# Splitting the feed-forward transpose exchange into half-steps on the sync queue, and re-spacing the high/low splits of its result on the scalar and vector engines

A Trainium2 kernel in raw Bass, reviewed for correctness before it was run.

## The reference

~~~python
import jax, jax.numpy as jnp
from jax import lax
import numpy as np
D_MODEL = 1024
BATCH = 1
SEQ = 256
DEPTH = 2
HEAD_DIM = 64
MOBA_HEADS = 8
SWA_HEADS = 8
SWA_KV_HEADS = 2
MOBA_WIDTH = MOBA_HEADS * HEAD_DIM
SWA_WIDTH = SWA_HEADS * HEAD_DIM
SWA_KV_WIDTH = SWA_KV_HEADS * HEAD_DIM
MIX_WIDTH = MOBA_WIDTH + SWA_WIDTH
IN_WIDTH = 3 * MOBA_WIDTH + SWA_WIDTH + 2 * SWA_KV_WIDTH
MOBA_BLOCK = 256
MOBA_TOPK = 3
MOBA_Q_CHUNK = 32
SWA_WINDOW = 128
D_FF = -(-8 * D_MODEL // (3 * 256)) * 256
ROPE_THETA = 10000.0
EPS = 1e-6
NEG_INF = -1e30
SPLIT_OFFSETS = [MOBA_WIDTH, 2 * MOBA_WIDTH, 3 * MOBA_WIDTH,
                 3 * MOBA_WIDTH + SWA_WIDTH, 3 * MOBA_WIDTH + SWA_WIDTH + SWA_KV_WIDTH]
kernel_name = "hymba_moba_swa_sink_sandwich_trunk"
def rms_norm(x, g):
    xf = x.astype(jnp.float32)
    y = xf * lax.rsqrt(jnp.mean(xf * xf, axis=-1, keepdims=True) + EPS)
    return (y * g.astype(jnp.float32)).astype(x.dtype)
def rope_tables(seq):
    inv = 1.0 / (ROPE_THETA ** (jnp.arange(0, HEAD_DIM, 2, dtype=jnp.float32) / HEAD_DIM))
    ang = jnp.arange(seq, dtype=jnp.float32)[:, None] * inv[None, :]
    return jnp.cos(ang), jnp.sin(ang)
def apply_rope(x, cos, sin):
    x1, x2 = jnp.split(x.astype(jnp.float32), 2, axis=-1)
    c = cos[None, :, None, :]
    s = sin[None, :, None, :]
    return jnp.concatenate([x1 * c - x2 * s, x2 * c + x1 * s], axis=-1).astype(x.dtype)
def moba_attention(q, k, v):
    b, s, h, d = q.shape
    nb = -(-s // MOBA_BLOCK)
    pad = nb * MOBA_BLOCK - s
    scale = d ** -0.5
    qh = jnp.transpose(q, (0, 2, 1, 3))
    def to_blocks(a):
        a = jnp.pad(jnp.transpose(a, (0, 2, 1, 3)), ((0, 0), (0, 0), (0, pad), (0, 0)))
        return a.reshape(b, h, nb, MOBA_BLOCK, d)
    kb, vb = to_blocks(k), to_blocks(v)
    k_mean = jnp.mean(kb.astype(jnp.float32), axis=3)
    q_blk = jnp.arange(s) // MOBA_BLOCK
    gate = jnp.einsum('bhtd,bhnd->bhtn', qh.astype(jnp.float32), k_mean)
    fully_past = jnp.arange(nb)[None, :] < q_blk[:, None]
    gate = jnp.where(fully_past, gate, -jnp.inf)
    n_sel = min(MOBA_TOPK, nb)
    _, sel = lax.top_k(gate, n_sel)
    nc = s // MOBA_Q_CHUNK
    def to_chunks(a):
        a = a.reshape(a.shape[:2] + (nc, MOBA_Q_CHUNK) + a.shape[3:])
        return jnp.moveaxis(a, 2, 0)
    bi = jnp.arange(b)[:, None, None, None]
    hi = jnp.arange(h)[None, :, None, None]
    def chunk_fn(args):
        qc, selc, ci = args
        t = ci * MOBA_Q_CHUNK + jnp.arange(MOBA_Q_CHUNK)
        blk = t[0] // MOBA_BLOCK
        ks = kb[bi, hi, selc]
        vs = vb[bi, hi, selc]
        valid = jnp.arange(n_sel) < blk
        lp = jnp.einsum('bhcd,bhcjkd->bhcjk', qc, ks,
                        preferred_element_type=jnp.float32) * scale
        lp = jnp.where(valid[None, None, None, :, None], lp, NEG_INF)
        lp = lp.reshape(b, h, MOBA_Q_CHUNK, n_sel * MOBA_BLOCK)
        k_own = lax.dynamic_index_in_dim(kb, blk, axis=2, keepdims=False)
        v_own = lax.dynamic_index_in_dim(vb, blk, axis=2, keepdims=False)
        lo = jnp.einsum('bhcd,bhkd->bhck', qc, k_own,
                        preferred_element_type=jnp.float32) * scale
        kpos = blk * MOBA_BLOCK + jnp.arange(MOBA_BLOCK)
        lo = jnp.where(kpos[None, :] <= t[:, None], lo, NEG_INF)
        p = jax.nn.softmax(jnp.concatenate([lp, lo], axis=-1), axis=-1)
        pp = p[..., :n_sel * MOBA_BLOCK].reshape(b, h, MOBA_Q_CHUNK, n_sel, MOBA_BLOCK)
        po = p[..., n_sel * MOBA_BLOCK:]
        return (jnp.einsum('bhcjk,bhcjkd->bhcd', pp.astype(v.dtype), vs)
                + jnp.einsum('bhck,bhkd->bhcd', po.astype(v.dtype), v_own))
    o = lax.map(chunk_fn, (to_chunks(qh), to_chunks(sel), jnp.arange(nc)))
    o = jnp.moveaxis(o, 0, 2).reshape(b, h, s, d)
    return jnp.transpose(o, (0, 2, 1, 3))
def swa_sink_attention(q, k, v, sinks):
    b, s, hq, d = q.shape
    hkv = k.shape[2]
    g = hq // hkv
    w = SWA_WINDOW
    nblk = s // w
    scale = d ** -0.5
    qb = q.reshape(b, nblk, w, hkv, g, d)
    def band(a):
        ab = a.reshape(b, nblk, w, hkv, d)
        prev = jnp.pad(ab, ((0, 0), (1, 0), (0, 0), (0, 0), (0, 0)))[:, :-1]
        return jnp.concatenate([prev, ab], axis=2)
    kb, vb = band(k), band(v)
    logits = jnp.einsum('bnqhgd,bnphd->bhgnqp', qb, kb,
                        preferred_element_type=jnp.float32) * scale
    qpos = jnp.arange(nblk)[:, None, None] * w + jnp.arange(w)[None, :, None]
    kpos = jnp.arange(nblk)[:, None, None] * w - w + jnp.arange(2 * w)[None, None, :]
    diff = qpos - kpos
    mask = (diff >= 0) & (diff < w) & (kpos >= 0)
    logits = jnp.where(mask, logits, NEG_INF)
    sink = jnp.broadcast_to(sinks.astype(jnp.float32).reshape(hkv, g)[None, :, :, None, None, None],
                            logits.shape[:-1] + (1,))
    p = jax.nn.softmax(jnp.concatenate([logits, sink], axis=-1), axis=-1)[..., :-1]
    o = jnp.einsum('bhgnqp,bnphd->bnqhgd', p.astype(v.dtype), vb)
    return o.reshape(b, s, hq, d)
def hybrid_layer(x, cos, sin, w_in, b_in, w_out, g_attn_pre, g_attn_post, g_moba_out,
                 g_swa_out, sinks, g_ffn_pre, g_ffn_post, w_gate, w_up, w_down):
    b, s, _ = x.shape
    h = rms_norm(x, g_attn_pre)
    proj = jnp.einsum('bsd,de->bse', h, w_in) + b_in
    mq, mk, mv, sq, sk, sv = jnp.split(proj, SPLIT_OFFSETS, axis=-1)
    mq = apply_rope(mq.reshape(b, s, MOBA_HEADS, HEAD_DIM), cos, sin)
    mk = apply_rope(mk.reshape(b, s, MOBA_HEADS, HEAD_DIM), cos, sin)
    mv = mv.reshape(b, s, MOBA_HEADS, HEAD_DIM)
    sq = apply_rope(sq.reshape(b, s, SWA_HEADS, HEAD_DIM), cos, sin)
    sk = apply_rope(sk.reshape(b, s, SWA_KV_HEADS, HEAD_DIM), cos, sin)
    sv = sv.reshape(b, s, SWA_KV_HEADS, HEAD_DIM)
    mo = rms_norm(moba_attention(mq, mk, mv).reshape(b, s, MOBA_WIDTH), g_moba_out)
    so = rms_norm(swa_sink_attention(sq, sk, sv, sinks).reshape(b, s, SWA_WIDTH), g_swa_out)
    mix = jnp.concatenate([mo, so], axis=-1)
    x = x + rms_norm(jnp.einsum('bse,ed->bsd', mix, w_out), g_attn_post)
    h = rms_norm(x, g_ffn_pre)
    f = jax.nn.silu(jnp.einsum('bsd,df->bsf', h, w_gate)) * jnp.einsum('bsd,df->bsf', h, w_up)
    x = x + rms_norm(jnp.einsum('bsf,fd->bsd', f, w_down), g_ffn_post)
    return x
def setup_inputs(seed: int = 0) -> dict:
    key = jax.random.key(seed)
    ks = jax.random.split(key, 16)
    f32 = jnp.float32
    def nrm(k, shape, scale):
        return jax.random.normal(k, shape, f32) * scale
    def gain(k, width):
        return 1.0 + 0.05 * jax.random.normal(k, (DEPTH, width), f32)
    return {
        "x": jax.random.normal(ks[0], (BATCH, SEQ, D_MODEL), f32),
        "w_in": nrm(ks[1], (DEPTH, D_MODEL, IN_WIDTH), D_MODEL ** -0.5),
        "b_in": nrm(ks[2], (DEPTH, IN_WIDTH), 0.02),
        "w_out": nrm(ks[3], (DEPTH, MIX_WIDTH, D_MODEL), MIX_WIDTH ** -0.5),
        "g_attn_pre": gain(ks[4], D_MODEL),
        "g_attn_post": gain(ks[5], D_MODEL),
        "g_moba_out": gain(ks[6], MOBA_WIDTH),
        "g_swa_out": gain(ks[7], SWA_WIDTH),
        "attn_sinks": nrm(ks[8], (DEPTH, SWA_HEADS), 0.5),
        "g_ffn_pre": gain(ks[9], D_MODEL),
        "g_ffn_post": gain(ks[10], D_MODEL),
        "w_gate": nrm(ks[11], (DEPTH, D_MODEL, D_FF), D_MODEL ** -0.5),
        "w_up": nrm(ks[12], (DEPTH, D_MODEL, D_FF), D_MODEL ** -0.5),
        "w_down": nrm(ks[13], (DEPTH, D_FF, D_MODEL), D_FF ** -0.5),
    }
def reference(x, w_in, b_in, w_out, g_attn_pre, g_attn_post, g_moba_out, g_swa_out,
              attn_sinks, g_ffn_pre, g_ffn_post, w_gate, w_up, w_down):
    cos, sin = rope_tables(x.shape[1])
    for i in range(DEPTH):
        x = hybrid_layer(x, cos, sin, w_in[i], b_in[i], w_out[i], g_attn_pre[i], g_attn_post[i],
                         g_moba_out[i], g_swa_out[i], attn_sinks[i], g_ffn_pre[i], g_ffn_post[i],
                         w_gate[i], w_up[i], w_down[i])
    return x
_drawn_inputs = setup_inputs
def setup_inputs(seed=0):
    import zlib
    import numpy as np
    out = dict(_drawn_inputs(seed))
    spreads = {}
    factors = {'attn_sinks': 3.348}
    for name, (base, spread) in spreads.items():
        noise = np.random.default_rng([zlib.crc32(name.encode()), seed]).standard_normal(out[name].shape)
        drawn = base * np.exp(spread * noise) if base else spread * noise
        out[name] = __import__('jax').numpy.asarray(drawn.astype(out[name].dtype))
    for name, factor in factors.items():
        out[name] = (out[name] * factor).astype(out[name].dtype)
    return out
~~~

## The kernel before

This version passed the check below.

Parts that the change does not touch are left out, as marked.

~~~python
from contextlib import ExitStack
import concourse.bass as bass
from concourse import mybir
F32 = mybir.dt.float32
F32R = mybir.dt.float32r
BF16 = mybir.dt.bfloat16
ACT = mybir.ActivationFunctionType
ALU = mybir.AluOpType
AX = mybir.AxisListType
P = 128
D = 1024
T = 2
SEQ = P * T
HEAD = 64
HEADS = 8
GROUP = HEADS * HEAD
KV = 2 * HEAD
IN = 4 * GROUP + 2 * KV
FF = 2816
BANK = 512
SCALE = HEAD ** -0.5
EPS = 1e-6
NEG = -1e30
MOBA, SWA = 0, 1
BLOCK = 2048
BLOCKS = [("in", 0, 8, 3 * GROUP + GROUP, 256)]
for col in (3 * GROUP, GROUP, 0, 2 * GROUP):
    BLOCKS += [("in", k, 4, col, BANK) for k in (0, 4)]
FIRST_OUT = len(BLOCKS)
BLOCKS += [("out", k, 4, col, BANK) for k in (4, 0) for col in (0, BANK)]
FIRST_FFN = len(BLOCKS)
FFN_CHUNKS = -(-FF // BANK)
# ... lines 33 to 35 left out
FIRST_DOWN = len(BLOCKS)
KF = FF // P
KF_OWN = 20
BLOCKS += [("down", k, 2, 0, D) for k in range(0, KF, 2)]
NB = len(BLOCKS)
PROJ_COLS = [(4 * GROUP, 256), (3 * GROUP, BANK), (GROUP, BANK), (0, BANK), (2 * GROUP, BANK)]
RAW = 3
SLOTS = 4
SKIP_AT = 38
def slot(b, slots=SLOTS):
    return b % slots if b < SKIP_AT else (b - NB) % slots
def before(b, slots=SLOTS):
    c = b - 1
    while slot(c % NB, slots) != slot(b, slots):
        c -= 1
    return c
def freed_by(b):
    needs = [max(before(x) for x in range(c + 1)) for c in range(NB)]
    return [c for c in range(NB) if needs[c] == b]
def completes(b, t):
# ... lines 56 to 63 left out
ROUNDS = [(0, (0, 1, 2, 3)), (1, (0, 1)), (1, (2, 3))]
class Order:
# ... lines 66 to 70 left out
    def tick(self, name):
        assert self.names[self.said % self.n] == name, (self.names[self.said % self.n], name)
        self.said += 1
    def before(self, L, name):
        return L * self.n + self.at[name]
    def done(self, L, name):
        return L * self.n + self.at[name] + 1
HOLDS = [[] for _ in range(8)]
# ... lines 79 to 81 left out
for c in range(2):
    HOLDS[2 + c].append(("out", 0, c))
    HOLDS[c].append(("out", 1, c))
for c in range(FFN_CHUNKS):
    for t in range(T):
        HOLDS[2 - 2 * t].append(("gate", c, t))
# ... lines 88 to 101 left out
BANK_OF = {name: b for b in range(8) for name in HOLDS[b]}
def trunk(nc, x_in, b_in, g_attn_pre, g_attn_post, g_moba, g_swa, sinks_in,
          g_ffn_pre, g_ffn_post, w_blocks, cos_in, sin_in, xT_first_in, xT_second_in, out):
    depth = b_in.shape[0]
    with ExitStack() as ctx:
        def sb(name, shape, dt=F32):
            return ctx.enter_context(nc.sbuf_tensor(name, shape, dt))
        def sem(name):
            return ctx.enter_context(nc.semaphore(name))
# ... lines 111 to 156 left out
        bank = [ctx.enter_context(nc.psum_tensor(f"bank{b}", [P, BANK], F32)) for b in range(8)]
# ... lines 158 to 190 left out
        sink_exp_ready = sem("sink_exp_ready")
        probsT_used = sem("probsT_used")
        o_ready = sem("o_ready")
        rstd_o_ready = sem("rstd_o_ready")
        o_scaled = sem("o_scaled")
        eps_added = sem("eps_added")
        half_ready = sem("half_ready")
        squares_ready = [sem(f"squares_ready{t}") for t in range(T)]
        crossed_in = [sem(f"crossed_in{t}") for t in range(T)]
        f_hi_ready = sem("f_hi_ready")
        f_lo_ready = sem("f_lo_ready")
        pool_step = sem("pool_step")
        dve_step = sem("dve_step")
        HELD = [Order(names) for names in HOLDS]
        RAW_IN = [Order([b for b in range(NB) if slot(b, RAW) == n]) for n in range(RAW)]
        USED = Order([b for b in range(NB) if not completes(b, T - 1)])
        tiles = [(ph, t) for ph in range(2) for t in range(T)]
        X_READY, ROWS, SQ_X, R_X, R_Y = (Order(tiles) for _ in range(5))
        SQ_Y = Order([(ph, t, c) for ph, t in tiles for c in range(2)])
        groups = [(SWA, 0), (SWA, 1), (MOBA, 0), (MOBA, 1)]
        O_READY, R_O, O_SCALED = (Order(groups) for _ in range(3))
        later = [(1, 1), (2, 0), (2, 1), (3, 0), (3, 1)]
        turns = [[(0, 0), (0, 1), (1, 0)] + later, [(0, 0), (1, 0), (0, 1)] + later]
        def turned(L, key):
            return len(turns[0]) * L + turns[min(L, 1)].index(key) + 1
        rounds = [(g, r) for g in (SWA, MOBA) for r in range(3)]
        MAX = Order(rounds)
        PV = Order([(g, r, j) for g, r in rounds for j in range(2) if r == 1 or j == 0])
        SINK_ARG, SINK_EXP = Order([0, 1]), Order([0, 1])
        HIT = Order([("ht", 0, 0, 0), ("ht", 0, 0, 1), ("ht", 0, 1, 0), ("ht", 0, 1, 1), ("mix", SWA, 0),
                     ("mix", SWA, 1), ("mix", MOBA, 0), ("mix", MOBA, 1), ("ht", 1, 0, 0), ("ht", 1, 0, 1),
                     ("ht", 1, 1, 0), ("ht", 1, 1, 1)])
        F_PARTS = Order([(c, t) for c in range(FFN_CHUNKS) for t in range(T)])
        def transposed(name):
            if name[0] == "ht":
                return actT, 4 * name[3], 4, name[2]
            if name[0] == "mix":
                return actT, 4 * name[1], 4, name[2]
            if 4 * name[1] < KF_OWN:
                return fT, 4 * name[1], 4, name[2]
            return actT, 4 * name[1] - KF_OWN, KF - 4 * name[1], name[2]
        def f_blocks(c):
            return min(4, KF - 4 * c)
        def f_count(L, c):
            return L * FFN_CHUNKS + c + 1
        def f_view(c, t):
            return crossed[t][:, 0:f_blocks(c) * P].rearrange("p (i k b) -> p k i b", i=4, b=32)
        def f_part(s, c, t):
            dst, k, nk, _ = transposed(("ft", c, t))
            return dst[s][:, k:k + nk, tokens(t)].rearrange("p k (i b) -> p k i b", b=32)
        def tokens(t):
            return slice(t * P, (t + 1) * P)
        def broadcast(row, width):
            return row.rearrange("(a n) -> a n", a=1).broadcast_to([P, width])
        block = ctx.enter_context(nc.Block())
        @block.sync
        def _(sp):
            def place_free(sem, count):
                sp.wait_ge(sem, count)
                sp.sem_inc(places_free, 1)
            def load_block(L, b, wait=True):
                r = slot(b, RAW)
                if wait:
                    place_free(lo_ready, L * NB + before(b, RAW) + 1)
                sp.dma_start(raw[:, r, :], w_blocks[L, b]).then_inc(raw_in[r], 16)
            def load_bias(L, ci):
                col, n = PROJ_COLS[ci]
                sp.dma_start(bias[:, ci % 2, 0:n], broadcast(b_in[L, col:col + n], n)).then_inc(bias_in[ci % 2], 16)
            def load_sinks(L):
                sp.dma_start(sinks[:].rearrange("p j i -> p (j i)"), broadcast(sinks_in[L], HEADS)
                             ).then_inc(sinks_loaded, 16)
            def projected(L, ci, t):
                name = ("proj", ci, t)
                place_free(drained[BANK_OF[name]], HELD[BANK_OF[name]].done(L, name) + 1)
            def exchange(L, c, t):
                place_free(squares_ready[t], f_count(L, c))
                if L or c:
                    place_free(f_lo_ready, F_PARTS.before(L, (c, t)) - 1)
                n = 32 * f_blocks(c)
                for i in range(4):
                    for j in range(4):
                        sp.dma_start(work[32 * j:32 * j + 32, 4 + t, i * n:(i + 1) * n],
                                     work[32 * i:32 * i + 32, 2 + t, j * n:(j + 1) * n]).then_inc(crossed_in[t], 16)
            def load_first(half):
                part = slice(half * BLOCK // 2, (half + 1) * BLOCK // 2)
                sp.dma_start(raw[:, 0, part], w_blocks[0, 0, :, part]).then_inc(raw_in[0] if half else first_half_in, 16)
            load_first(0)
            load_first(1)
            load_block(0, 1, wait=False)
            load_block(0, 2, wait=False)
            load_bias(0, 0)
            sp.dma_start(cos[:], cos_in.rearrange("(t p) n -> p t n", p=P)).then_inc(tables_in, 16)
            sp.dma_start(sin[:], sin_in.rearrange("(t p) n -> p t n", p=P)).then_inc(tables_in, 16)
            sp.dma_start(x[:, 0, :], x_in[0, 0:P, :]).then_inc(x_in_done[0], 16)
            sp.dma_start(x[:, 1, :], x_in[0, P:SEQ, :]).then_inc(x_in_done[1], 16)
            load_block(0, 3)
            load_sinks(0)
            load_bias(0, 1)
            for L in range(depth):
                for b in range(RAW + 1, NB):
                    load_block(L, b)
                    if b == 6:
                        place_free(rows_ready, ROWS.done(L, (0, 1)))
                        sp.dma_start(gain_a[:, 0:GROUP], broadcast(g_moba[L], GROUP)).then_inc(gain_a_in, 16)
                        sp.dma_start(gain_a[:, GROUP:D], broadcast(g_swa[L], GROUP)).then_inc(gain_a_in, 16)
                        sp.dma_start(gain_b[:], broadcast(g_attn_post[L], D)).then_inc(gain_b_in, 16)
                    if b == 7:
                        projected(L, 0, 1)
                        load_bias(L, 2)
                    if b == 9:
                        projected(L, 1, 1)
                        load_bias(L, 3)
                    if b == 11:
                        projected(L, 2, 1)
                        load_bias(L, 4)
                    if b == 15:
                        projected(L, 4, 1)
                        sp.dma_start(gain_ffn, broadcast(g_ffn_pre[L], D)).then_inc(gain_ffn_in, 16)
                    for c in range(FFN_CHUNKS):
                        if b == FIRST_FFN + 4 * c + (8 if c == FFN_CHUNKS - 1 else 10):
                            for t in range(T):
                                exchange(L, c, t)
                    if b == 24:
                        place_free(x_ready, X_READY.done(L, (0, 1)))
                        sp.dma_start(gain_b[:], broadcast(g_ffn_post[L], D)).then_inc(gain_b_in, 16)
                if L < depth - 1:
                    following = L + 1
                    place_free(rows_ready, ROWS.done(L, (1, 1)))
                    sp.dma_start(gain_a[:], broadcast(g_attn_pre[following], D)).then_inc(gain_a_in, 16)
                    load_bias(following, 0)
                    load_bias(following, 1)
                    load_sinks(following)
                    for b in range(RAW + 1):
                        load_block(following, b)
            sp.wait_ge(x_ready, X_READY.done(depth - 1, (1, 0)))
            sp.dma_start(out[0, tokens(0), :], x[:, 0, :]).then_inc(out_done, 16)
            for c in range(2):
                sp.wait_ge(half_ready, c + 1)
                cols = slice(c * BANK, (c + 1) * BANK)
                sp.dma_start(out[0, tokens(1), cols], x[:, 1, cols]).then_inc(out_done, 16)
            sp.wait_ge(out_done, 16 * 3)
        @block.gpsimd
        def _(pool):
            for b in range(8):
                pool.sem_inc(drained[b], 1)
            pool.sem_inc(block_used, USED.n)
            for t in range(T):
                for half in range(2):
                    b = BANK_OF["ht", 0, t, half]
                    HELD[b].tick(("ht", 0, t, half))
                    pool.sem_inc(full[b], 1)
                    pool.sem_inc(drained[b], 1)
                    HIT.tick(("ht", 0, t, half))
                    pool.sem_inc(hiT_ready, 1)
                ROWS.tick((0, t))
                pool.sem_inc(rows_ready, 1)
            nc.gpsimd.memset(ident[:], 0.0).then_inc(const_ready, 1)
            nc.gpsimd.memset(masks[:], 0.0).then_inc(const_ready, 1)
            nc.gpsimd.memset(minus_half, -0.5).then_inc(const_ready, 1)
            nc.gpsimd.memset(eps, EPS).then_inc(const_ready, 1)
            pool.wait_ge(const_ready, 4)
            nc.gpsimd.affine_select(out=ident[:], in_=ident[:], compare_op=ALU.not_equal, fill=1.0, base=0,
                                    pattern=[[-1, P]], channel_multiplier=1).then_inc(const_ready, 1)
            for n in (1, 3):
                nc.gpsimd.affine_select(out=masks[:, n, :], in_=masks[:, n, :], compare_op=ALU.is_ge, fill=NEG,
                                        base=0, pattern=[[-1, P]], channel_multiplier=1).then_inc(const_ready, 1)
            nc.gpsimd.affine_select(out=masks[:, 2, :], in_=masks[:, 2, :], compare_op=ALU.is_gt, fill=NEG,
                                    base=0, pattern=[[1, P]], channel_multiplier=-1).then_inc(const_ready, 1)
            PER_LAYER = 12
            n_step = [0]
            def link(L, ins):
                n_step[0] += 1
                ins.then_inc(pool_step, 1)
                pool.wait_ge(pool_step, n_step[0])
            def rms_x(L, ph, t):
                pool.wait_ge(squares_x, SQ_X.done(L, (ph, t)))
                nc.gpsimd.tensor_tensor(ss_x[:, t:t + 1], ss_x[:, t:t + 1], eps, ALU.add).then_inc(eps_added, 1)
                pool.wait_ge(eps_added, R_X.done(L, (ph, t)))
                nc.gpsimd.tensor_tensor(rstd_x[:, t:t + 1], ss_x[:, t:t + 1], minus_half, ALU.pow
                                        ).then_inc(rstd_x_ready, 1)
                R_X.tick((ph, t))
            def rms_y(L, ph, t):
                pool.wait_ge(squares_y, SQ_Y.done(L, (ph, t, 0)))
                link(L, nc.gpsimd.tensor_tensor(ss_y[:, t, 0:1], ss_y[:, t, 0:1], eps, ALU.add))
                pool.wait_ge(squares_y, SQ_Y.done(L, (ph, t, 1)))
                link(L, nc.gpsimd.tensor_tensor(ss_y[:, t, 0:1], ss_y[:, t, 0:1], ss_y[:, t, 1:2], ALU.add))
                nc.gpsimd.tensor_tensor(rstd_y[:, t:t + 1], ss_y[:, t, 0:1], minus_half, ALU.pow
                                        ).then_inc(rstd_y_ready, 1)
                R_Y.tick((ph, t))
            def rms_o(L, g, t):
                b = BANK_OF["pv", g, t]
                pool.wait_ge(drained[b], HELD[b].done(L, ("pv", g, t)) + 1)
                link(L, nc.gpsimd.tensor_tensor(ss_o[:, t:t + 1], ss_o[:, t:t + 1], eps, ALU.add))
                nc.gpsimd.tensor_tensor(rstd_o[:, t:t + 1], ss_o[:, t:t + 1], minus_half, ALU.pow
                                        ).then_inc(rstd_o_ready, 1)
                R_O.tick((g, t))
# ... lines 387 to 406 left out
        def _(act):
            def hi(L, b, wait=True):
                r = slot(b, RAW)
                act.wait_ge(raw_in[r], RAW_IN[r].done(L, b) * 16)
                last = before(b)
                if last < 0 and completes(last % NB, T - 1):
                    pass
# ... lines 414 to 441 left out
            def hi_f(L, c, t):
                act.wait_ge(crossed_in[t], 256 * f_count(L, c))
                nc.scalar.activation(f_part("h", c, t), f_view(c, t), ACT.Copy).then_inc(f_hi_ready, 1)
                F_PARTS.tick((c, t))
            def sum_x(L, ph, t):
                into = junk[ph][t] if (L, ph) != (0, 0) else work[:, t, :].bitcast(BF16)
# ... lines 448 to 479 left out
            def keep_probsT(L, g, r):
                for j in range(2):
                    act.wait_ge(full[4 + j], HELD[4 + j].done(L, ("pt", g, r, j)))
                    if (g, r) != (SWA, 0):
                        pg, pr = rounds[rounds.index((g, r)) - 1]
                        if j == 0 or pr == 1:
                            act.wait_ge(probsT_used, PV.done(L, (pg, pr, j)))
                        else:
# ... lines 488 to 524 left out
            for L in range(depth):
                if L == 0:
                    after(L, 0)
                    keep_qk(L, 0, 0)
                    keep_qk(L, 1, 0)
                    after(L, 1)
                    after(L, 2)
                else:
                    hiT(L, ("ht", 0, 1, 0))
                    hiT(L, ("ht", 0, 1, 1))
                    keep_qk(L, 0, 0)
                    keep_qk(L, 1, 0)
                    after(L, 0)
                    after(L, 1)
                    after(L, 2)
                exps(L, SWA, 0)
                sink_exps(L, 0)
                keep_qk(L, 0, 1)
                keep_probsT(L, SWA, 0)
                after(L, 3)
                keep_qk(L, 1, 1)
                after(L, 4)
                exps(L, SWA, 1)
                sum_o(L, SWA, 0)
                keep_probsT(L, SWA, 1)
                keep_qk(L, 2, 0)
                exps(L, SWA, 2)
                sink_exps(L, 1)
                keep_qk(L, 2, 1)
                keep_probsT(L, SWA, 2)
                after(L, 5)
                after(L, 6)
                keep_qk(L, 3, 0)
                sum_o(L, SWA, 1)
                keep_qk(L, 3, 1)
                exps(L, MOBA, 0)
                hiT(L, ("mix", SWA, 0))
                keep_probsT(L, MOBA, 0)
                after(L, 7)
                exps(L, MOBA, 1)
                hiT(L, ("mix", SWA, 1))
                sum_o(L, MOBA, 0)
                keep_probsT(L, MOBA, 1)
                after(L, 8)
                hiT(L, ("mix", MOBA, 0))
                exps(L, MOBA, 2)
                keep_probsT(L, MOBA, 2)
                sum_o(L, MOBA, 1)
                sum_y(L, 0, 0)
                after(L, 9)
                hiT(L, ("mix", MOBA, 1))
                act.wait_ge(x_ready, X_READY.done(L, (0, 0)))
                sum_x(L, 1, 0)
                after(L, 10)
                hiT(L, ("ht", 1, 0, 0))
                hiT(L, ("ht", 1, 0, 1))
                sum_y(L, 0, 1, (0,))
                after(L, 11)
                sum_y(L, 0, 1, (1,))
                after(L, 12)
                act.wait_ge(x_ready, X_READY.done(L, (0, 1)))
                sum_x(L, 1, 1)
                hiT(L, ("ht", 1, 1, 0))
                hiT(L, ("ht", 1, 1, 1))
                silus(L, 0, 0)
                after(L, 13)
                after(L, 14)
                silus(L, 0, 1)
                after(L, 15)
                after(L, 16)
                for c in range(1, FFN_CHUNKS):
                    b = FIRST_FFN + 4 * c
                    after(L, b)
                    silus(L, c, 0)
                    silus(L, c, 1)
                    after(L, b + 1)
                    hi_f(L, c - 1, 0)
                    hi_f(L, c - 1, 1)
                    for q in range(2, 2 if c == FFN_CHUNKS - 1 else 4):
                        after(L, b + q)
                for b in range(FIRST_DOWN, NB - 4):
                    after(L, b)
                    if b == FIRST_DOWN + 2:
                        hi_f(L, FFN_CHUNKS - 1, 0)
                        hi_f(L, FFN_CHUNKS - 1, 1)
                sum_y(L, 1, 0)
                if L < depth - 1:
                    hi(L + 1, 0)
                    act.wait_ge(x_ready, X_READY.done(L, (1, 0)))
                    sum_x(L + 1, 0, 0)
                    hiT(L + 1, ("ht", 0, 0, 0))
                    hiT(L + 1, ("ht", 0, 0, 1))
                    hi(L + 1, 1)
                    hi(L + 1, 2)
                sum_y(L, 1, 1)
                if L < depth - 1:
                    hi(L + 1, 3)
                    act.wait_ge(x_ready, X_READY.done(L, (1, 1)))
                    sum_x(L + 1, 0, 1)
        @block.vector
        def _(dve):
            PER_LAYER = 20
            n_step = [0]
            def link(L, ins):
                n_step[0] += 1
                ins.then_inc(dve_step, 1)
                dve.wait_ge(dve_step, n_step[0])
            def lo(L, b):
                dve.wait_ge(hi_ready, L * NB + b + 1)
                nc.vector.tensor_tensor(w["l"][:, slot(b), :], raw[:, slot(b, RAW), :],
                                        w["h"][:, slot(b), :].bitcast(F32), ALU.subtract).then_inc(lo_ready, 1)
            def after(L, b):
                for c in freed_by(b):
                    lo(L, c)
            def lo_early(half):
                dve.wait_ge(hi_ready if half else hi_half, 1)
                part = slice(half * BLOCK // 2, (half + 1) * BLOCK // 2)
                nc.vector.tensor_tensor(w["l"][:, 0, part], raw[:, 0, part], w["h"][:, 0, part].bitcast(F32),
                                        ALU.subtract).then_inc(lo_ready if half else lo_half, 1)
            def loT_early(t, half):
                for k in range(4 * half, 4 * half + 4):
                    dve.wait_ge(hiT_first[t], k + 1)
                    nc.vector.scalar_tensor_tensor(actT["l"][:, k, tokens(t)], xT[t][:, k, :], gT[:, k:k + 1],
                                                   actT["h"][:, k, tokens(t)].bitcast(F32), ALU.mult, ALU.subtract
                                                   ).then_inc(loT_first[t], 1)
            def loT(L, name):
                b = BANK_OF[name]
                dst, k, nk, t = transposed(name)
                dve.wait_ge(hiT_ready, HIT.done(L, name))
                nc.vector.tensor_tensor(dst["l"][:, k:k + nk, tokens(t)],
                                        bank[b][:, 0:nk * P].rearrange("p (k n) -> p k n", k=nk),
                                        dst["h"][:, k:k + nk, tokens(t)].bitcast(F32), ALU.subtract
                                        ).then_inc(drained[b], 1)
            def scale_rows(L, ph, t):
                if ph == 0:
                    dve.wait_ge(gain_a_in, L * 3 * 16)
                else:
                    dve.wait_ge(gain_ffn_in, (L + 1) * 16)
                gain = gain_ffn if ph else gain_a[:]
                nc.vector.tensor_tensor(y[t].rearrange("p a n -> p (a n)"), x[:, t, :], gain, ALU.mult
                                        ).then_inc(rows_ready, 1)
                ROWS.tick((ph, t))
            def project(L, ci, t):
                b = BANK_OF["proj", ci, t]
                n = PROJ_COLS[ci][1]
                if t == 0:
                    dve.wait_ge(bias_in[ci % 2], (L * (3 - ci % 2) + ci // 2 + 1) * 16)
                if ci == 0:
                    dve.wait_ge(rstd_x_ready, R_X.done(L, (0, t)))
                dve.wait_ge(full[b], HELD[b].done(L, ("proj", ci, t)))
                dst = v[MOBA][:, t, :] if ci == 4 else stage
                if ci < 4 and (L, ci, t) != (0, 0, 0):
                    dve.wait_ge(rotated, turned(L, (ci, t)) - 1)
                if ci == 0:
                    n = KV
                    nc.vector.scalar_tensor_tensor(v[SWA][:, t, :], bank[b][:, KV:2 * KV], rstd_x[:, t:t + 1],
                                                   bias[:, 0, KV:2 * KV], ALU.mult, ALU.add)
# ... lines 682 to 782 left out
            def swiglu(L, c, t):
# ... lines 784 to 788 left out
                if c:
                    dve.wait_ge(squares_ready[t], f_count(L, c - 1))
                nc.vector.scalar_tensor_tensor(f[t][:, 0:n], bank[b][:, 0:n], rstd_x[:, t:t + 1], silu[t][:, 0:n],
                                               ALU.mult, ALU.mult).then_inc(drained[b], 1)
            def squares_f(L, c, t):
                b = BANK_OF["up", c, t]
                n = P * f_blocks(c)
                dve.wait_ge(drained[b], HELD[b].done(L, ("up", c, t)) + 1)
                if L or c:
                    dve.wait_ge(crossed_in[t], 256 * (f_count(L, c) - 1))
                nc.vector.transpose(squares[t][:, 0:n].rearrange("p (j k b) -> p j k b", j=4, b=32),
                                    f[t][:, 0:n].rearrange("p (k j b) -> p j k b", j=4, b=32)
                                    ).then_inc(squares_ready[t], 1)
            def lo_f(L, c, t):
                dve.wait_ge(f_hi_ready, F_PARTS.done(L, (c, t)))
                nc.vector.tensor_tensor(f_part("l", c, t), f_view(c, t), f_part("h", c, t).bitcast(F32), ALU.subtract
                                        ).then_inc(f_lo_ready, 1)
            nc.vector.memset(still, 0.0).then_inc(still_ready, 1)
            dve.wait_ge(xT_in_done[0], 16)
# ... lines 808 to 816 left out
            for L in range(depth):
# ... lines 818 to 830 left out
                else:
                    project(L, 0, 0)
                    lo(L, 3)
                    loT(L, ("ht", 0, 1, 0))
                    loT(L, ("ht", 0, 1, 1))
                    project(L, 1, 0)
                    project(L, 0, 1)
                    after(L, 0)
                    after(L, 1)
                    maxima(L, SWA, 0)
                    project(L, 1, 1)
                    project(L, 2, 0)
                    after(L, 2)
                    normalise(L, SWA, 0)
                    maxima(L, SWA, 1)
                project(L, 2, 1)
                if L:
                    after(L, 3)
                project(L, 3, 0)
                maxima(L, SWA, 2)
                if L == 0:
                    after(L, 3)
                scale_o(L, SWA, 0)
                after(L, 4)
                project(L, 3, 1)
                normalise(L, SWA, 1)
                after(L, 5)
                maxima(L, MOBA, 0)
                project(L, 4, 0)
                scale_o(L, SWA, 1)
                loT(L, ("mix", SWA, 0))
                after(L, 6)
                after(L, 7)
                normalise(L, MOBA, 0)
                maxima(L, MOBA, 1)
                project(L, 4, 1)
                loT(L, ("mix", SWA, 1))
                scale_o(L, MOBA, 0)
                after(L, 8)
                loT(L, ("mix", MOBA, 0))
                maxima(L, MOBA, 2)
                normalise(L, MOBA, 1)
                scale_y(L, 0, 0)
                scale_o(L, MOBA, 1)
                update_x(L, 0, 0)
                loT(L, ("mix", MOBA, 1))
                dve.wait_ge(x_ready, X_READY.done(L, (0, 0)))
                scale_rows(L, 1, 0)
                after(L, 9)
                loT(L, ("ht", 1, 0, 0))
                loT(L, ("ht", 1, 0, 1))
                after(L, 10)
                after(L, 11)
                scale_y(L, 0, 1)
                update_x(L, 0, 1)
                dve.wait_ge(x_ready, X_READY.done(L, (0, 1)))
                scale_rows(L, 1, 1)
                after(L, 12)
                loT(L, ("ht", 1, 1, 0))
                loT(L, ("ht", 1, 1, 1))
                after(L, 13)
                after(L, 14)
                swiglu(L, 0, 0)
                after(L, 15)
                squares_f(L, 0, 0)
                swiglu(L, 0, 1)
                after(L, 16)
                squares_f(L, 0, 1)
                for c in range(1, FFN_CHUNKS):
                    b = FIRST_FFN + 4 * c
                    end = b + (1 if c == FFN_CHUNKS - 1 else 3)
                    after(L, b)
                    for q in range(b + 1, end):
                        after(L, q)
                        if q == b + 1:
                            lo_f(L, c - 1, 0)
                            lo_f(L, c - 1, 1)
                    if c == FFN_CHUNKS - 1:
                        lo_f(L, c - 1, 0)
                        lo_f(L, c - 1, 1)
                    swiglu(L, c, 0)
                    swiglu(L, c, 1)
                    squares_f(L, c, 0)
                    after(L, end)
                    squares_f(L, c, 1)
                for b in range(FIRST_DOWN, NB - 4):
                    after(L, b)
                    if b == FIRST_DOWN + 2:
                        lo_f(L, FFN_CHUNKS - 1, 0)
                        lo_f(L, FFN_CHUNKS - 1, 1)
                scale_y(L, 1, 0)
                update_x(L, 1, 0)
                if L < depth - 1:
                    dve.wait_ge(x_ready, X_READY.done(L, (1, 0)))
                    scale_rows(L + 1, 0, 0)
                    lo(L + 1, 0)
                    loT(L + 1, ("ht", 0, 0, 0))
                    loT(L + 1, ("ht", 0, 0, 1))
                    lo(L + 1, 1)
                    lo(L + 1, 2)
                scale_y(L, 1, 1)
                if L == depth - 1:
                    finish_x()
                else:
                    update_x(L, 1, 1)
                    dve.wait_ge(x_ready, X_READY.done(L, (1, 1)))
                    scale_rows(L + 1, 0, 1)
                assert n_step[0] == (L + 1) * PER_LAYER, n_step
        @block.tensor
        def _(pe):
            def claim(L, name):
                b = BANK_OF[name]
                HELD[b].tick(name)
                pe.wait_ge(drained[b], HELD[b].before(L, name) + 1)
                return bank[b]
            def landed(L, name):
                b = BANK_OF[name]
                pe.wait_ge(drained[b], HELD[b].done(L, name) + 1)
            def multiply(L, t, b, halves=(0, 1)):
                m, k0, nk, col, n = BLOCKS[b]
                first = k0 == (4 if m == "out" else 0)
                final = completes(b, t)
                if m == "in":
                    names = [("proj", (b + 1) // 2, t)]
                elif m == "down":
                    names = [("down", t, c) for c in range(2)]
                elif m == "out":
                    names = [("out", t, col // BANK)]
                else:
                    names = [(m, col // BANK, t)]
                if halves[0] == 0:
                    if t == 0:
                        pe.wait_ge(lo_ready, L * NB + b + 1)
                    if first:
                        for name in names:
                            claim(L, name)
                left, at = (fT, k0) if m == "down" else (actT, k0)
                if m == "down" and k0 >= KF_OWN:
                    left, at = actT, k0 - KF_OWN
                n = min(n, BANK)
                right = {s: w[s][:, slot(b), :].rearrange("p (k n) -> p k n", k=nk) for s in "hl"}
                steps = [(k, s, r, name) for k in range(halves[0] * nk // 2, (halves[-1] + 1) * nk // 2)
                         for s, r in (("h", "h"), ("h", "l"), ("l", "h")) for name in names]
                if final:
                    steps.sort(key=lambda step: names.index(step[3]))
                for k, s, r, name in steps:
                    c = name[2] if m == "down" else 0
                    ins = nc.tensor.matmul(bank[BANK_OF[name]][:, 0:n], left[s][:, at + k, tokens(t)],
                                           right[r][:, k, c * BANK:c * BANK + n],
                                           start=first and k == 0 and (s, r) == ("h", "h"),
                                           stop=name in final and k == nk - 1 and (s, r) == ("l", "h"))
                    if name in final and k == nk - 1 and (s, r) == ("l", "h"):
                        ins.then_inc(full[BANK_OF[name]], 1)
                if t == T - 1 and halves[-1] == 1 and not final:
                    ins.then_inc(block_used, 1)
                    USED.tick(b)
            def early(b, t, half, *parts, last=False):
                name = ("proj", b, t)
                nk, n = BLOCKS[b][2], BLOCKS[b][4]
                ks = range(half * nk // 2, (half + 1) * nk // 2) if b == 0 else range(nk)
                right = {s: w[s][:, b, :].rearrange("p (k n) -> p k n", k=nk) for s in "hl"}
                for s, r in parts:
# ... lines 993 to 1064 left out
            def f_landed(L, c):
                pe.wait_ge(f_lo_ready, F_PARTS.done(L, (c, T - 1)))
            def rows_landed(L, ph, t):
                for half in range(2):
# ... lines 1069 to 1085 left out
            for L in range(depth):
# ... lines 1087 to 1200 left out
                rows_landed(L, 1, 0)
                b = FIRST_FFN
                multiply(L, 0, b)
                multiply(L, 0, b + 1)
# ... lines 1205 to 1211 left out
                multiply(L, 1, b + 3)
                for c in range(1, FFN_CHUNKS):
                    b = FIRST_FFN + 4 * c
                    for q in range(2 if c == FFN_CHUNKS - 1 else 4):
                        multiply(L, 0, b + q)
                        multiply(L, 1, b + q)
                f_landed(L, FFN_CHUNKS - 3)
                for b in range(FIRST_DOWN, NB - 4):
                    multiply(L, 0, b)
                    multiply(L, 1, b)
                f_landed(L, FFN_CHUNKS - 1)
                for b in range(NB - 4, NB):
                    multiply(L, 0, b)
# ... lines 1225 to 1229 left out
def kernel(**inputs):
# ... lines 1231 to 1252 left out
    args = [nc.dram_tensor("in_" + n, a.shape, mybir.dt.from_np(a.dtype), kind="ExternalInput").ap()
            for n, a in arrays.items()]
    args.append(nc.dram_tensor("out", (1, SEQ, D), F32, kind="ExternalOutput").ap())
# ... lines 1256 to 1259 left out
~~~

## The change

Each feed-forward chunk is transposed by 32x32 blocks on the vector engine, then 16 small DMAs per token tile move the blocks across partitions. The change splits each exchange into two halves of eight DMAs and issues one half after each of four consecutive weight loads, so that a burst of 32 small DMAs no longer delays the weight stream. On the scalar and vector engines, `hi_f` and `lo_f` are moved later, behind further weight splits and behind the last chunk's `swiglu`. This gives the exchange time to land without stalling those engines.

~~~diff
--- before.py
+++ after.py
@@ -261,14 +261,15 @@
                              ).then_inc(sinks_loaded, 16)
             def projected(L, ci, t):
                 name = ("proj", ci, t)
                 place_free(drained[BANK_OF[name]], HELD[BANK_OF[name]].done(L, name) + 1)
-            def exchange(L, c, t):
-                place_free(squares_ready[t], f_count(L, c))
-                if L or c:
-                    place_free(f_lo_ready, F_PARTS.before(L, (c, t)) - 1)
+            def exchange(L, c, t, half):
+                if half == 0:
+                    place_free(squares_ready[t], f_count(L, c))
+                    if L or c:
+                        place_free(f_lo_ready, F_PARTS.before(L, (c, t)) - 1)
                 n = 32 * f_blocks(c)
-                for i in range(4):
+                for i in (2 * half, 2 * half + 1):
                     for j in range(4):
                         sp.dma_start(work[32 * j:32 * j + 32, 4 + t, i * n:(i + 1) * n],
                                      work[32 * i:32 * i + 32, 2 + t, j * n:(j + 1) * n]).then_inc(crossed_in[t], 16)
             def load_first(half):
@@ -306,11 +307,11 @@
                     if b == 15:
                         projected(L, 4, 1)
                         sp.dma_start(gain_ffn, broadcast(g_ffn_pre[L], D)).then_inc(gain_ffn_in, 16)
                     for c in range(FFN_CHUNKS):
-                        if b == FIRST_FFN + 4 * c + (8 if c == FFN_CHUNKS - 1 else 10):
-                            for t in range(T):
-                                exchange(L, c, t)
+                        after_swiglu = b - (FIRST_FFN + 4 * c + (7 if c == FFN_CHUNKS - 1 else 9))
+                        if 0 <= after_swiglu < 4:
+                            exchange(L, c, after_swiglu // 2, after_swiglu % 2)
                     if b == 24:
                         place_free(x_ready, X_READY.done(L, (0, 1)))
                         sp.dma_start(gain_b[:], broadcast(g_ffn_post[L], D)).then_inc(gain_b_in, 16)
                 if L < depth - 1:
@@ -597,15 +598,17 @@
                     after(L, b)
                     silus(L, c, 0)
                     silus(L, c, 1)
                     after(L, b + 1)
+                    if c < FFN_CHUNKS - 1:
+                        after(L, b + 2)
                     hi_f(L, c - 1, 0)
                     hi_f(L, c - 1, 1)
-                    for q in range(2, 2 if c == FFN_CHUNKS - 1 else 4):
-                        after(L, b + q)
+                    if c < FFN_CHUNKS - 1:
+                        after(L, b + 3)
                 for b in range(FIRST_DOWN, NB - 4):
                     after(L, b)
-                    if b == FIRST_DOWN + 2:
+                    if b == FIRST_DOWN + 4:
                         hi_f(L, FFN_CHUNKS - 1, 0)
                         hi_f(L, FFN_CHUNKS - 1, 1)
                 sum_y(L, 1, 0)
                 if L < depth - 1:
@@ -901,22 +904,22 @@
                     end = b + (1 if c == FFN_CHUNKS - 1 else 3)
                     after(L, b)
                     for q in range(b + 1, end):
                         after(L, q)
-                        if q == b + 1:
-                            lo_f(L, c - 1, 0)
-                            lo_f(L, c - 1, 1)
-                    if c == FFN_CHUNKS - 1:
+                    if c < FFN_CHUNKS - 1:
                         lo_f(L, c - 1, 0)
                         lo_f(L, c - 1, 1)
                     swiglu(L, c, 0)
                     swiglu(L, c, 1)
+                    if c == FFN_CHUNKS - 1:
+                        lo_f(L, c - 1, 0)
+                        lo_f(L, c - 1, 1)
                     squares_f(L, c, 0)
                     after(L, end)
                     squares_f(L, c, 1)
                 for b in range(FIRST_DOWN, NB - 4):
                     after(L, b)
-                    if b == FIRST_DOWN + 2:
+                    if b == FIRST_DOWN + 4:
                         lo_f(L, FFN_CHUNKS - 1, 0)
                         lo_f(L, FFN_CHUNKS - 1, 1)
                 scale_y(L, 1, 0)
                 update_x(L, 1, 0)
~~~

## The check

The check is the build for the chip, then a run in the instruction-level simulator with its race detector on. The run must end, and the outputs must be finite and agree with the reference within bounds. The ways it can end:

A. it passes
B. a data race: two accesses to the same memory (SBUF, PSUM or DRAM) that nothing orders, a PSUM bank conflict among them
C. a semaphore race: a wait that different increments can meet, or an increment or clear that is not ordered with a wait and can change what the wait sees
D. deadlock or hang: instructions wait on each other for ever, whether the build finds the cycle, the simulator stops, or the run times out
E. NaN or inf turns up in an output or on the way
F. wrong values: finite, but they differ from the reference by more than the check allows
G. a read of memory that was never written or still holds another tile's data, or an access out of bounds
H. the build refuses the kernel: no space, an operand or instruction that the hardware rules do not allow, or a check of the builder such as low-precision accumulation
I. the chip stops the program with an error

## The review, before the run

Numbers used throughout: `FIRST_FFN` = 13 and `FFN_CHUNKS` = 6. Chunks 0 to 4 have four blocks each and chunk 5 has blocks 33 and 34. `FIRST_DOWN` = 35 and `NB` = 46.

**Checked and found safe**
- `crossed_in[t]` counts: two halves of 8 DMAs at 16 each still give 256 per (c, t), which matches `256 * f_count(L, c)`.
- Half 1 has no wait of its own. It follows half 0 on the same in-order sync queue, so the `squares_ready` and `f_lo_ready` waits cover it.
- Reuse of `crossed[t]`: `F_PARTS.before(L, (c, t)) - 1` equals 12L + 2c + t - 1, which is the completion of `lo_f(c-1, t)`.
- Reuse of `squares[t]`: `squares_f` still waits for the whole previous exchange.
- Chunk 5 lands in `actT`. `hi_f(5, t)` follows `swiglu(5, t)`, which follows the last gate/up matmul for that tile, so PE has finished reading `actT` there.
- PE reads of `fT`: down blocks 35 to 41 cover k 0 to 13, inside chunks 0 to 3 (`f_landed(L, FFN_CHUNKS - 3)`). Later blocks wait for chunk 5.
- The order of `hi` and `lo` over weight blocks still increases. `link` counts and `F_PARTS` ticks are unchanged. Shapes, dtypes and arithmetic are untouched.

**Chunks 0 to 3 on the sync queue**
- Exchange c has its halves after loads 22+4c to 25+4c.
- The last half follows load 25+4c, which waits for `lo(22+4c)`. The vector engine runs that before `lo_f(c)`, and the scalar engine runs `hi(22+4c)` before `hi_f(c)`. There is no cycle.

**The tail, which deserves the least trust**
- Chunk 4 starts at 13+16+9 = 38, so its halves fall at b = 38, 39, 40, 41.
- Chunk 5 starts at 13+20+7 = 40, so its halves fall at b = 40, 41, 42, 43. The two windows overlap.

The sync queue therefore issues, in order:
1. load 40
2. `exchange(4, 1, 0)`
3. `exchange(5, 0, 0)`
4. load 41
5. `exchange(4, 1, 1)`
6. `exchange(5, 0, 1)`

Step 3 executes `place_free(squares_ready[t], f_count(L, c))`, so the queue stops until `squares_f(5, 0)` has run.

On the vector engine, iteration c = 5 now runs `after(33)`, `swiglu(5,0)`, `swiglu(5,1)`, `lo_f(4,0)`, `lo_f(4,1)`, `squares_f(5,0)`.
- `lo_f(4,1)` waits for `f_hi_ready` from `hi_f(4,1)`.
- `hi_f(4,1)` waits for `crossed_in[1]` to reach 256*5 = 1280 in layer 0.
- At that point `crossed_in[1]` can hold at most 4*256 + 128 = 1152. The other 128 come from step 5, queued behind step 3.

The cycle is: `exchange(5,0,0)` needs `squares_f(5,0)`, which needs `lo_f(4,1)`, then `hi_f(4,1)`, then `exchange(4,1,1)`, which stands behind `exchange(5,0,0)`. No other increment can break it.

A second cycle exists even without step 3. Load 41 uses raw slot (41-46)%3 = 1, last used by block 38, so it waits for `lo(38)`. `lo(38)` runs in `after(36)`, behind `lo_f(4,1)`. On the scalar engine `hi(38)` likewise stands behind `hi_f(4,1)`. `exchange(4,1,1)` comes after load 41, so this also closes.

The earlier version issued the whole of exchange 4 after load 39, which needs only `lo(35)`, and all of exchange 5 after load 41. Neither cycle existed there.

PE soon runs out of work too: down blocks from 38 on need splits the stalled engines never make. This happens in layer 0 in every run and does not depend on timing. No unordered access or ambiguous wait was found before that point.

Chances: A 2%, B 1%, C 1%, D 94%, E 0.3%, F 0.7%, G 0.3%, H 0.5%, I 0.2%.
Forecast: D

## The result

The version deadlocked.

~~~text
DeadlockException: Deadlock detected!
simulate(): machine quiescent with 43 timeline(s) still parked — deadlock:
  core 0 I-1353: parked on SemWait { wait: SyncWait { sync_type: semaphore, id: 164, ant_name: Some("crossed_in1"), wait_mode: sem_ge_imm, wait_value: Some(1280), wait_reg: None }, receive_overhead_ns: 8 }
  core 0 I-1355: parked on DeviceAcquire { device: Engine { engine: Activation, component: WAIT_STAGE }, role: OTHER, parts: DeviceParts { mask: 65535, mode: 0 } }
  core 0 I-2170: parked on SemWait { wait: SyncWait { sync_type: semaphore, id: 165, ant_name: Some("f_hi_ready"), wait_mode: sem_ge_imm, wait_value: Some(10), wait_reg: None }, receive_overhead_ns: 7 }
  core 0 I-2172: parked on DeviceAcquire { device: Engine { engine: DVE, component: WAIT_STAGE }, role: OTHER, parts: DeviceParts { mask: 65535, mode: 0 } }
  core 0 I-386: parked on SemWait { wait: SyncWait { sync_type: semaphore, id: 161, ant_name: Some("squares_ready0"), wait_mode: sem_ge_imm, wait_value: Some(6), wait_reg: None }, receive_overhead_ns: 0 }
  core 0 I-4125: parked on DeviceAcquire { device: Engine { engine: PE, component: WAIT_STAGE }, role: OTHER, parts: DeviceParts { mask: 65535, mode: 0 } }
  core 0 I-4125: parked on SemWait { wait: SyncWait { sync_type: semaphore, id: 126, ant_name: Some("lo_ready"), wait_mode: sem_ge_imm, wait_value: Some(39), wait_reg: None }, receive_overhead_ns: 29 }
  core 0 I-4126: parked on DeviceAcquire { device: Engine { engine: PE, component: WAIT_STAGE }, role: OTHER, parts: DeviceParts { mask: 65535, mode: 0 } }
  core 0 I-4127: parked on DeviceAcquire { device: Engine { engine: PE, component: WAIT_STAGE }, role: OTHER, parts: DeviceParts { mask: 65535, mode: 0 } }
  core 0 I-4128: parked on DeviceAcquire { device: Engine { engine: PE, component: WAIT_STAGE }, role: OTHER, parts: DeviceParts { mask: 65535, mode: 0 } }
  core 0 I-4129: parked on DeviceAcquire { device: Engine { engine: PE, component: WAIT_STAGE }, role: OTHER, parts: DeviceParts { mask: 65535, mode: 0 } }
  core 0 I-4130: parked on DeviceAcquire { device: Engine { engine: PE, component: WAIT_STAGE }, role: OTHER, parts: DeviceParts { mask: 65535, mode: 0 } }
  core 0 I-4131: parked on DeviceAcquire { device: Engine { engine: PE, component: WAIT_STAGE }, role: OTHER, parts: DeviceParts { mask: 65535, mode: 0 } }
  core 0 I-4132: parked on DeviceAcquire { device: Engine { engine: PE, component: WAIT_STAGE }, role: OTHER, parts: DeviceParts { mask: 65535, mode: 0 } }
  core 0 I-4136: parked on DeviceA
~~~

## The repair

A later version passed the same check. Against the failing version:

~~~diff
--- before.py
+++ after.py
@@ -302,19 +302,19 @@
                         projected(L, 1, 1)
                         load_bias(L, 3)
                     if b == 11:
                         projected(L, 2, 1)
                         load_bias(L, 4)
                     if b == 15:
                         projected(L, 4, 1)
                         sp.dma_start(gain_ffn, broadcast(g_ffn_pre[L], D)).then_inc(gain_ffn_in, 16)
                     for c in range(FFN_CHUNKS):
-                        after_swiglu = b - (FIRST_FFN + 4 * c + (7 if c == FFN_CHUNKS - 1 else 9))
+                        after_swiglu = b - (FIRST_FFN + 4 * c + 9)
                         if 0 <= after_swiglu < 4:
                             exchange(L, c, after_swiglu // 2, after_swiglu % 2)
                     if b == 24:
                         place_free(x_ready, X_READY.done(L, (0, 1)))
                         sp.dma_start(gain_b[:], broadcast(g_ffn_post[L], D)).then_inc(gain_b_in, 16)
                 if L < depth - 1:
                     following = L + 1
                     place_free(rows_ready, ROWS.done(L, (1, 1)))
                     sp.dma_start(gain_a[:], broadcast(g_attn_pre[following], D)).then_inc(gain_a_in, 16)
@@ -595,27 +595,27 @@
                 after(L, 16)
                 for c in range(1, FFN_CHUNKS):
                     b = FIRST_FFN + 4 * c
                     after(L, b)
                     silus(L, c, 0)
                     silus(L, c, 1)
                     after(L, b + 1)
                     if c < FFN_CHUNKS - 1:
                         after(L, b + 2)
-                    hi_f(L, c - 1, 0)
-                    hi_f(L, c - 1, 1)
-                    if c < FFN_CHUNKS - 1:
+                        hi_f(L, c - 1, 0)
+                        hi_f(L, c - 1, 1)
                         after(L, b + 3)
                 for b in range(FIRST_DOWN, NB - 4):
                     after(L, b)
-                    if b == FIRST_DOWN + 4:
-                        hi_f(L, FFN_CHUNKS - 1, 0)
-                        hi_f(L, FFN_CHUNKS - 1, 1)
+                    for c, at in ((FFN_CHUNKS - 2, 1), (FFN_CHUNKS - 1, 5)):
+                        if b == FIRST_DOWN + at:
+                            hi_f(L, c, 0)
+                            hi_f(L, c, 1)
                 sum_y(L, 1, 0)
                 if L < depth - 1:
                     hi(L + 1, 0)
                     act.wait_ge(x_ready, X_READY.done(L, (1, 0)))
                     sum_x(L + 1, 0, 0)
                     hiT(L + 1, ("ht", 0, 0, 0))
                     hiT(L + 1, ("ht", 0, 0, 1))
                     hi(L + 1, 1)
                     hi(L + 1, 2)
@@ -904,29 +904,32 @@
                     end = b + (1 if c == FFN_CHUNKS - 1 else 3)
                     after(L, b)
                     for q in range(b + 1, end):
                         after(L, q)
                     if c < FFN_CHUNKS - 1:
                         lo_f(L, c - 1, 0)
                         lo_f(L, c - 1, 1)
                     swiglu(L, c, 0)
                     swiglu(L, c, 1)
-                    if c == FFN_CHUNKS - 1:
-                        lo_f(L, c - 1, 0)
-                        lo_f(L, c - 1, 1)
-                    squares_f(L, c, 0)
+                    if c < FFN_CHUNKS - 1:
+                        squares_f(L, c, 0)
                     after(L, end)
-                    squares_f(L, c, 1)
+                    if c < FFN_CHUNKS - 1:
+                        squares_f(L, c, 1)
                 for b in range(FIRST_DOWN, NB - 4):
                     after(L, b)
-                    if b == FIRST_DOWN + 4:
-                        lo_f(L, FFN_CHUNKS - 1, 0)
-                        lo_f(L, FFN_CHUNKS - 1, 1)
+                    for c, at in ((FFN_CHUNKS - 2, 1), (FFN_CHUNKS - 1, 5)):
+                        if b == FIRST_DOWN + at:
+                            lo_f(L, c, 0)
+                            lo_f(L, c, 1)
+                    if b == FIRST_DOWN + 1:
+                        squares_f(L, FFN_CHUNKS - 1, 0)
+                        squares_f(L, FFN_CHUNKS - 1, 1)
                 scale_y(L, 1, 0)
                 update_x(L, 1, 0)
                 if L < depth - 1:
                     dve.wait_ge(x_ready, X_READY.done(L, (1, 0)))
                     scale_rows(L + 1, 0, 0)
                     lo(L + 1, 0)
                     loT(L + 1, ("ht", 0, 0, 0))
                     loT(L + 1, ("ht", 0, 0, 1))
                     lo(L + 1, 1)
~~~

## Which parts matter

Each of these was run through the same check:

- only the part of the repair at lines 604 to 606 (from `hi_f(L, c - 1, 0)`) of the failing version: was refused by the build ("AssertionError: ((4, 0), (5, 0)) /   line 407, in trunk: @block.scalar /   line 610, in _: hi_f(L, FFN_CHUNKS - 1, 0)")
- only the part of the repair at lines 610 to 612 (from `if b == FIRST_DOWN + 4:`) of the failing version: was refused by the build ("AssertionError: ((5, 0), (4, 0)) /   line 407, in trunk: @block.scalar /   line 612, in _: hi_f(L, c, 0)")
- the repair without its part at lines 604 to 606 (from `hi_f(L, c - 1, 0)`) of the failing version: was refused by the build ("AssertionError: ((5, 0), (4, 0)) /   line 407, in trunk: @block.scalar /   line 612, in _: hi_f(L, c, 0)")
- the repair without its part at lines 610 to 612 (from `if b == FIRST_DOWN + 4:`) of the failing version: was refused by the build ("AssertionError: ((4, 0), (5, 0)) /   line 407, in trunk: @block.scalar /   line 610, in _: hi_f(L, FFN_CHUNKS - 1, 0)")
- only the part of the repair at lines 311 to 311 (from `after_swiglu = b - (FIRST_FFN + 4 * c + (7 if c == FFN_CHUNKS - 1 else`) of the failing version: deadlocked, as before
- only the part of the repair at lines 913 to 923 (from `if c == FFN_CHUNKS - 1:`) of the failing version: deadlocked, as before

## Why

**The lines**

The fault lies between the new issue window on the sync queue and the places of `hi_f` and `lo_f` for chunk 4. The window is `after_swiglu = b - (FIRST_FFN + 4 * c + (7 if c == FFN_CHUNKS - 1 else 9))`. With `FIRST_FFN` = 13, chunk 4 issues its halves after loads 38, 39, 40 and 41. Chunk 5 issues its halves after loads 40, 41, 42 and 43.

**Code order on each engine, layer 0**

- Sync: load 40, `exchange(4,1,0)`, `exchange(5,0,0)`, load 41, `exchange(4,1,1)`.
- Scalar, last trip (c = 5): `hi_f(4,0)`, `hi_f(4,1)`. The down loop follows with its `after` calls.
- Vector, last trip: `lo_f(4,0)`, `lo_f(4,1)`, `squares_f(5,0)`. The down loop's `after` calls come later.

**How the message comes about**

1. `exchange(5,0,0)` waits for `squares_ready0` at `f_count(0,5)` = 6. That increment comes from `squares_f(5,0)`.
2. The vector engine stands ahead of it in `lo_f(4,1)`, waiting for `f_hi_ready` at 10. Pair (4,1) has index 9 in `F_PARTS`.
3. The scalar engine stands in `hi_f(4,1)`, waiting for `crossed_in1` at 256 × 5 = 1280.
4. By count, `crossed_in1` reaches only 4 × 256 + 8 × 16 = 1152. The last 128 belong to `exchange(4,1,1)`, which is behind `exchange(5,0,0)`.

The tool names these three waits with these values. The PE's wait for `lo_ready` at 39 is a consequence: it needs `lo(38)`, which the vector engine reaches only in `after(36)`.

**A second cycle**

Load 41 uses raw slot 1, last used by block 38, so it also waits for `lo(38)`. That lies behind `lo_f(4,1)`, while `exchange(4,1,1)` lies behind load 41. The repair of line 311 alone moves chunk 5 to loads 42 to 45 and takes away the first cycle. That run still deadlocked, as this second cycle predicts.

**The repair**

- Line 311 puts all of chunk 4's exchange ahead of chunk 5's.
- Lines 604 to 606 and 610 to 612 belong together. They move `hi_f(4, t)` to just after `after(36)`, past the split of block 38. Either one alone, or the repair without either one, fails the tick assertion on `F_PARTS`, because chunk 4 is then missing or done twice.
- Lines 913 to 923 move `lo_f(4, t)` past `lo(38)` and keep `squares_f(5, t)` behind it. Alone, this part deadlocked: by the code the first cycle is untouched, and the scalar engine also still stops in `hi_f(4,1)` ahead of the down loop.

`lo(38)`, which load 41 needs, then stands ahead of every wait for `exchange(4,1,1)` on the scalar and vector engines, and chunk 5's exchange comes after that. This cures the order. No check is silenced.

By the code, leaving out line 311 brings back the first cycle, and leaving out lines 913 to 923 brings back the second. Both are not run. With the rest of the repair, leaving chunk 5's `hi_f` and `lo_f` at trip `FIRST_DOWN + 4` would close no cycle by the waits shown, so their move to `FIRST_DOWN + 5` looks like spacing only (not run).

The halving itself, and the moves for chunks 0 to 3, are not at fault: the repaired version keeps them and passes.

**Not settled**

The tool prints the awaited values, not the values reached, and its list is cut off. The scalar engine's `after` is among the left-out lines, so `hi(38)` standing in its `after(36)` is inferred. The messages of the runs of line 311 alone and of lines 913 to 923 alone are not shown beyond "deadlocked, as before".

## On a chip

Yes: the cycle is made of the program's own semaphore waits on in-order instruction streams, so the chip would stop in layer 0 and the run would end in a timeout. The Trainium skill's "Debugging Trainium Hangs" lists an unsatisfiable set of semaphore waits as a cause of kernel hangs. No chip run is shown.

## The review in hindsight

The forecast was right, and for the right cause. The step that decided it was writing out the sync queue over trips 40 and 41, where the two windows overlap, and then counting 1152 against the 1280 that `hi_f(4,1)` awaits. The three waits it chained are the ones the tool prints, and its remark that the PE runs out at block 38 matches `lo_ready` at 39.

The second cycle, through load 41 and `lo(38)`, was also worth the work: changing line 311 alone still deadlocked.

One argument is incomplete. The review says exchange 4 formerly came "after load 39, which needs only `lo(35)`". The queue must first pass load 38. `slot(38, RAW)` is (38 − 46) % 3 = 1 and `slot(37, RAW)` is 37 % 3 = 1, so load 38 waits for `lo(37)`, a stronger demand. The conclusion holds because `before(37)` is 33: `lo(37)` runs in `after(33)`, ahead of `lo_f(4, t)` in the earlier version.

## What to carry to other kernels

When a burst of DMAs is spread over several trips of an in-order queue, list the queue's real order for the last trips, where a special offset can make neighbouring windows overlap. For each piece moved later, collect every wait now ahead of it, buffer-reuse waits of ordinary loads included, and check that no engine must consume the piece before it satisfies one of those waits. After finding one cycle, look for another over the same piece: here removing the first alone still deadlocked.
